# A change to a kernel

A Trainium2 kernel in raw Bass. Each change is traced through the code before it is run; then its result is given, and at the end why.

## The inputs

From the reference program:

~~~python
D_MODEL = 1024
BATCH = 1
SEQ = 512
DEPTH = 2
N_A = DEPTH // 2
N_B = DEPTH - N_A
N_HEADS = 16
HEAD_DIM = D_MODEL // N_HEADS
CONV_W = 3
D_FF = 2816
Q_BLOCK = 128
EPS = 1e-6
DEPTH_2 = 1
GLA_HEADS = 4
GLA_DK = D_MODEL // 2 // GLA_HEADS
GLA_DV = D_MODEL // GLA_HEADS
GLA_QK_W = GLA_HEADS * GLA_DK
GLA_V_W = GLA_HEADS * GLA_DV
GLA_GATE_RANK = 16
GLA_GATE_NORMALIZER = 16.0
GLA_LOG_GATE_MIN = -0.5
GLA_CHUNK = 64
SWA_HEADS = 8
SWA_KV_HEADS = 2
SWA_HEAD_DIM = 128
SWA_Q_W = SWA_HEADS * SWA_HEAD_DIM
SWA_KV_W = SWA_KV_HEADS * SWA_HEAD_DIM
SWA_WINDOW = 128
SWA_BLOCK = 128
ROPE_THETA = 10000.0
D_FF_2 = -(-8 * D_MODEL // (3 * 256)) * 256
NORM_EPS = 1e-6
IN_SPLITS = (GLA_QK_W, GLA_QK_W, GLA_V_W, GLA_V_W, GLA_GATE_RANK, GLA_GATE_RANK,
             SWA_Q_W, SWA_KV_W, SWA_KV_W, D_MODEL, D_MODEL)
D_IN = sum(IN_SPLITS)
_drawn_inputs = setup_inputs
def setup_inputs(seed=0):
    out = dict(first_inputs(seed))
    for name, value in second_inputs(seed + 1).items():
        if name != "x":
            out[name + "_2"] = value
    return out
def setup_inputs(seed=0):
    import zlib
    import numpy as np
    out = dict(_drawn_inputs(seed))
    spreads = {}
    factors = {'attn_norm': 2.751,
     'ffn_norm': 4.208,
     'kv_norm': 8.0,
     'k_norm': 8.0,
     'q_norm': 8.0,
     'norm_mix_g_2': 4.615,
     'gla_gate_bias_fwd_2': 8.0,
     'gla_gate_up_bwd_2': 2.685,
     'gla_gate_bias_bwd_2': 64.0,
     'gla_out_norm_g_2': 27.096,
     'swa_q_norm_g_2': 23.423,
     'swa_k_norm_g_2': 23.124,
     'swa_sinks_2': 8.0,
     'norm_ffn_g_2': 16.435}
    for name, (base, spread) in spreads.items():
        noise = np.random.default_rng([zlib.crc32(name.encode()), seed]).standard_normal(out[name].shape)
        drawn = base * np.exp(spread * noise) if base else spread * noise
        out[name] = __import__('jax').numpy.asarray(drawn.astype(out[name].dtype))
    for name, factor in factors.items():
        out[name] = (out[name] * factor).astype(out[name].dtype)
    return out
~~~

## The kernel

This version passes the check below. Parts that the changes do not touch are left out, as marked.

~~~python
from contextlib import ExitStack
import numpy as np
import concourse.bass as bass
from concourse import mybir
F32 = mybir.dt.float32
F32R = mybir.dt.float32r
BF16 = mybir.dt.bfloat16
ACT = mybir.ActivationFunctionType
ALU = mybir.AluOpType
AX = mybir.AxisListType
P = 128
S = 512
D = 1024
KT = D // P
TB = S // P
FF = 2816
FT = FF // P
EPS = 1e-6
NEG = -1e30
HEADS = 16
HD = D // HEADS
PAIRS = HEADS // 2
# ... lines 23 to 42 left out
    def __init__(self, stream, ring, iters, units, first=0):
        self.first = first
# ... lines 45 to 54 left out
    def unit(self, i, j):
        return i * self.U + (self.base + j)
    def slot(self, j):
        return (j + self.first) % self.ring
# ... lines 59 to 67 left out
        self.engine, self.sem = engine, sem
# ... lines 69 to 84 left out
    def link(self, ins):
        self.n += 1
        ins.then_inc(self.sem, 1)
        self.engine.wait_ge(self.sem, self.value())
def loop(engine, iters, body, steps=None, start=0):
# ... lines 90 to 103 left out
def build(nc, T, out):
    with ExitStack() as ctx:
        sems = {}
        def sem(name):
            if name not in sems:
                sems[name] = ctx.enter_context(nc.semaphore(name))
            return sems[name]
        LINE = 512
        pos = [(nc.sbuf_base + 31) // 32 * 32]
        def at(name, shape, dt, offset=None):
            size = int(np.prod(shape[1:])) * (2 if dt == BF16 else 4)
            if offset is None:
                offset = pos[0]
                pos[0] += (size + 31) // 32 * 32
            return nc.alloc_sbuf_tensor_at(name, shape, dt, offset=offset)
        IDF = at("IDF", [P, P], F32)
        ONE = at("ONE", [P, P], F32)
        TINY = at("TINY", [P, 80], F32)
        MASKW = at("MASKW", [P, 3 * P], BF16)
        MUPPER, MCAUSAL = MASKW[:, 0:P], MASKW[:, 2 * P:3 * P]
        PRM = at("PRM", [P, N_PRM], F32)
# ... lines 125 to 135 left out
        XH = at("XH", [P, KT, S], F32R)
        XL = at("XL", [P, KT, S], F32R)
# ... lines 138 to 142 left out
        RING = at("RING", [P, 4, 2, KT, P], F32R)
        WH, WL = [RING[:, s, 0] for s in range(4)], [RING[:, s, 1] for s in range(4)]
        W_at = [None] * 10
        W = [None] * 10
# ... lines 147 to 149 left out
        BIG = pos[0]
        KB = 1024
# ... lines 152 to 156 left out
        XIN = at("XIN", [P, TB, D], F32, BIG)
        PROW = at("PROW", [P, 3, P], F32, BIG + 16 * KB)
        CST = at("CST", [P, C_GF], F32, BIG + 18 * KB)
# ... lines 160 to 163 left out
        XSS, XR, XRR = [TINY[:, c:c + TB] for c in (48, 52, 56)]
# ... lines 165 to 168 left out
        X2H = at("X2H", [P, KT, S], F32R, BIG)
        X2L = at("X2L", [P, KT, S], F32R, BIG + 16 * KB)
# ... lines 171 to 177 stand in the diff
        PROB = [[at(f"PROB{h}{q}", [P, (q + 1) * P], F32, BIG + (72 + 5 * h) * KB + (0, 512, 1536, 3072)[q])
                 for q in range(TB)] for h in range(2)]
        PT = [[at(f"PT{h}{j}", [P, (TB - j) * P], F32, (W_at[3 + 3 * h], W_at[4 + 3 * h], W_at[5] + 1024 * h,
                                                        W_at[4 + 3 * h] + 1536)[j]) if j != 2 else None for j in range(TB)] for h in range(2)]
        PT2 = at("PT2", [P, S], F32, W_at[5])
# ... lines 183 to 198 stand in the diff
            return ((3 + h, 0), (5 + h, 0), (7, h * 2 * P), (5 + h, 3 * P))[j]
        YGH = at("YGH", [P, KT, S], F32R, BIG)
        YGL = at("YGL", [P, KT, S], F32R, BIG + 16 * KB)
# ... lines 202 to 207 left out
        VG = [at(f"VG{k}", [P, TB, 2 * P], F32, BIG + (68, 52)[k] * KB) for k in range(2)]
        QS = [at(f"QS{k}", [P, S], F32, BIG + (72, 56)[k] * KB) for k in range(2)]
        KS = [at(f"KS{k}", [P, S], F32, BIG + (74, 58)[k] * KB) for k in range(2)]
        ON = at("ON", [P, TB, 2 * P], F32, BIG + 60 * KB)
        SD = [at(f"SD{d}", [P, NCH - 1, 2 * P], F32, BIG + (76 + 3 * d) * KB) for d in range(2)]
        SC = at("SC", [P, S], F32, BIG + 83 * KB)
        KTF = at("KTF", [P, S], F32, BIG + 85 * KB)
        QD = [at(f"QD{d}", [P, S], F32, W_at[3 + d]) for d in range(2)]
        KI = [at(f"KI{d}", [P, S], F32, W_at[5 + d]) for d in range(2)]
        KTT = [at(f"KTT{d}", [P, S], F32, W_at[7 + d]) for d in range(2)]
# ... lines 218 to 256 left out
        PS = ctx.enter_context(nc.psum_tensor("PS", [P, 8, S], F32))
# ... lines 258 to 261 left out
        def wphase(ring, iters, units, first=0):
            return WeightPhase(stream, ring, iters, units, first)
# ... lines 264 to 268 left out
        kvf, qg, b_out = rows(T["w_kvf"]), rows(T["b_w_qg"][0]), rows(T["b_w_out"][0])
# ... lines 270 to 272 left out
        def ffn_phases(l):
# ... lines 274 to 279 left out
            return wphase(4, FT // 2, u), wphase(3, KT // 2, d)
        ph = {}
        ph["mix"] = wphase(3, KT, [(a_in, 0, KT, col(D)), (a_in, 0, KT, col(2 * D)), (a_in, 0, KT, col(0))])
        ph["mix_out"] = wphase(4, 2, square_units(a_out))
        ph["up0"], ph["down0"] = ffn_phases(0)
# ... lines 285 to 292 stand in the diff
        def columns(w, *starts):
            return [(w, 0, KT, lambda i, c=c: c) for c in starts]
        ph["gla"] = wphase(4, 1, [u for i in range(GH) for u in columns(
            w_in, G_Q + i * P, G_K + i * P, G_V + 2 * i * P, G_V + (2 * i + 1) * P, G_R + 2 * i * P, G_R + (2 * i + 1) * P)])
        ph["ga"] = wphase(4, 1, columns(w_in, *[GA + m * P for m in range(5)]))
        SWA_DOUBLES = (S_K, S_Q, S_Q + 2 * P, S_V, S_Q + 4 * P, S_Q + 6 * P)
        ph["swa"] = wphase(4, 1, columns(w_in, *[c + u * P for c in SWA_DOUBLES for u in range(2)]), first=2)
# ... lines 300 to 307 left out
        high_done, split_done, unit_done = sem("weights_high"), sem("weights_split"), sem("unit_done")
# ... lines 309 to 315 left out
        ORDER = {0: 0, 1: 1, 2: 2, 3: 3, 4: 4, 5: 5}
# ... lines 317 to 397 left out
        def _(pe):
            def unit(p, i, j, bank, xh, xl, first=True, last=True, ready=None):
                pe.wait_ge(split_done, p.unit(i, j) + 1)
                s, (_, k0, nk, _) = p.slot(j), p.units[j]
                for k in range(nk):
                    if ready:
                        pe.wait_ge(ready[0], ready[2] + ready[1] * (k0 + k + 1))
                    o = PS[:, bank, :]
                    pe.matmul(o, WH[s][:, k, :], xh[:, k0 + k, :], start=first and k == 0, stop=False)
                    pe.matmul(o, WH[s][:, k, :], xl[:, k0 + k, :], start=False, stop=False)
                    mm = pe.matmul(o, WL[s][:, k, :], xh[:, k0 + k, :], start=False, stop=last and k == nk - 1)
                mm.then_inc(unit_done, 1)
# ... lines 410 to 472 left out
                         [(sem("ffn_a"), (l + 1) * FT), (sem("ffn_g"), (l + 1) * FT)])
            def scores(p):
                pe.wait_ge(sem("k_feature"), p + 1)
                pe.wait_ge(sem("q_feature"), p + 1)
                if p > 0:
                    pe.wait_ge(sem("pt_a"), 3 * p)
                    pe.wait_ge(sem("pt_b"), 3 * p)
                    pe.wait_ge(sem("pt_2"), p)
                kf, qf = KQF[0][p % 2], KQF[1][p % 2]
                def product_of(h, q):
                    n, r = (q + 1) * P, slice(HD * h, HD * h + HD)
# ... lines 484 to 486 left out
                product_of(0, 3).then_inc(sem("scores_a3"), 1)
                product_of(1, 3).then_inc(sem("scores_b3"), 1)
                product_of(0, 1).then_inc(sem("scores_a1"), 1)
                product_of(1, 2)
# ... lines 491 to 496 stand in the diff
                for h in range(2):
                    pe.wait_ge(sem("prob"), (2 * p + h + 1) * TB)
                    for j in (0, 1, 3, 2):
                        bank, c = prob_place(h, j)
                        for q in range(j, TB):
                            tr = pe.transpose(PS[:, bank, c + (q - j) * P:c + (q - j + 1) * P],
                                              PROB[h][q][:, j * P:(j + 1) * P], IDF[:, :])
# ... lines 504 to 511 stand in the diff
                pe.wait_ge(sem("pt_a"), 3 * (p + 1))
                pe.wait_ge(sem("pt_b"), 3 * (p + 1))
                pe.wait_ge(sem("pt_2"), p + 1)
                for j in range(TB):
                    for h in range(2):
# ... lines 517 to 556 stand in the diff
                    mm.then_inc(sem("half_done"), 1)
            def gate_half(n, half):
                p, bank = ph["late"], n % 2
                s = p.slot(n)
# ... lines 561 to 567 stand in the diff
                    o = PS[:, bank, :]
                    pe.matmul(o, WH[s][:, k, :], XH[:, k, :], start=k == 0, stop=False)
                    pe.matmul(o, WH[s][:, k, :], XL[:, k, :], start=False, stop=False)
                    mm = pe.matmul(o, WL[s][:, k, :], XH[:, k, :], start=False, stop=k == KT - 1)
                if half:
                    mm.then_inc(unit_done, 1)
            def narrow_products(n, ready):
                pe.wait_ge(sem("narrow"), ready)
                for k in range(KT):
                    pe.wait_ge(sem("resid"), tiles(n) + k + 1)
                    r = k % 4 * NC
                    mm = pe.matmul(PS[r:r + NC, 4, :], NAR[:, k, :], XT[:, k, :], start=k < 4, stop=k >= 4,
                                   skip_group_check=True)
                    if k >= 4:
                        mm.then_inc(sem("narrow_sum"), 1)
# ... lines 583 to 585 left out
            def attention():
                p = ph["gate"]
                narrow_products(1, 1)
                unit(p, 0, 0, 0, XH, XL, ready=(sem("xld"), 1, scaled(1)))
                row_sums(1)
                unit(p, 0, 1, 1, XH, XL)
                unit(p, 0, 2, 2, XH, XL)
                fold(W[1][:, 0:S], 2)
                pe.wait_ge(sem("narrow"), 2)
                for t in range(TB):
                    tr = pe.transpose(PS[:, 5, t * P:(t + 1) * P], W[0][:, t * P:(t + 1) * P], IDF[:, :])
# ... lines 597 to 648 stand in the diff
            def half_unit(p, j, half, bank, xh, xl, free=None, ready=None):
                s, o = p.slot(j), PS[:, bank, :]
                if half == 0:
                    pe.wait_ge(split_done, p.unit(0, j) + 1)
                    if free:
                        pe.wait_ge(*free)
                for k in range(4 * half, 4 * half + 4):
# ... lines 656 to 659 left out
                    mm = pe.matmul(o, WL[s][:, k, :], xh[:, k, :], start=False, stop=k == KT - 1)
                if half:
                    mm.then_inc(unit_done, 1)
            def token_block(p, j, t, half_sem, free, bank=0):
                s = p.slot(j)
                if t == 0:
                    pe.wait_ge(split_done, p.unit(0, j + 1) + 1)
# ... lines 667 to 670 left out
                for k in range(KT):
                    pe.matmul(o, XH[:, k, c], RING[:, s:s + 2, 0, k, :], start=k == 0, stop=False)
                    pe.matmul(o, XH[:, k, c], RING[:, s:s + 2, 1, k, :], start=False, stop=False)
                    mm = pe.matmul(o, XL[:, k, c], RING[:, s:s + 2, 0, k, :], start=False, stop=k == KT - 1)
# ... lines 675 to 694 left out
                        pe.wait_ge(sem("token_scale"), 2)
# ... lines 696 to 1003 left out
        def _(act):
            steps = Steps(act, sem("act_step"))
            link = steps.link
            def rsqrt(v, r, rr, ready, value, done):
                act.wait_ge(ready, value)
                link(act.activation(r, v, ACT.Ln))
                link(act.activation(r, r, ACT.Exp, scale=-0.5))
                act.activation(rr, r, ACT.Square).then_inc(done, 1)
            def norm(n):
                rsqrt(W[4][:, 0:S], W[5][:, 0:S], W[6][:, 0:S], sem("nv"), ORDER[n] + 2, sem("nrr"))
            def residual(n, iters, tpi, gains):
                def body(i):
                    for t in range(tpi):
# ... lines 1017 to 1023 left out
                        act.activation(W[2 + t % 2][:, 0:S], tile(XT, m), ACT.Square).then_inc(sem("sq"), 1)
                        for xh, _, row in gains:
                            act.activation(tile(xh, m), tile(XT, m), ACT.Copy,
                                           scale=column(PRM, m + row)).then_inc(sem("xhd"), 1)
                if gains:
                    loop(act, iters, body, steps)
            def ffn(l, n, conv, gains):
                norm(n)
                def body(i):
                    for q in range(2):
# ... lines 1034 to 1037 left out
                        act.wait_ge(sem("ffn_h"), m + l * FT + 1)
                        act.wait_ge(sem("prm_ready"), 4)
# ... lines 1040 to 1079 stand in the diff
                    act.wait_ge(sem("score_max"), p * NS + k + 1)
                    pr, c = PROB[h][q][:, :], 4 * h + q
                    act.activation(pr, pr, ACT.Exp, bias=NEGM[:, c:c + 1], scale=-1.0,
                                   accum_out=RS[:, c:c + 1]).then_inc(sem("exp"), 1)
            def scale_probs(p, h):
                act.wait_ge(sem("sums_inverted"), 2 * p + h + 1)
                for head, q in SOFT:
                    if head == h:
                        c = 4 * h + q
                        act.activation(PROB[h][q][:, :], PROB[h][q][:, :], ACT.Copy,
                                       scale=RINV[:, c:c + 1]).then_inc(sem("prob"), 1)
            def turned_probs(p):
                if p > 0:
                    act.wait_ge(sem("weighed"), p * 2 * TB)
                for j, done in ((0, 1), (1, 3), (3, 3)):
                    act.wait_ge(sem("prob_t"), 2 * p * TB + done)
                    bank, c = prob_place(0, j)
                    act.copy(PT[0][j][:, :], PS[:, bank, c:c + (TB - j) * P]).then_inc(sem("pt_a"), 1)
                act.wait_ge(sem("prob_t"), 2 * (p + 1) * TB)
                act.copy(PT2[:, :], PS[:, 7, :]).then_inc(sem("pt_2"), 1)
            def load_cums(p):
                for h in range(2):
                    if p > 0:
                        act.wait_ge(sem("score_max"), (p - 1) * NS + NS - 1 + h)
                    act.dma_start(CUM[h], cums[2 * p + h, :].partition_broadcast(P)).then_inc(sem("cums_loaded"), 16)
            def high_out(m):
# ... lines 1106 to 1108 left out
                    act.wait_ge(sem("o_read"), m + 1)
                if m == 0:
                    act.wait_ge(unit_done, ph["quads"].unit(0, 23) + 1)
                act.copy(OH[:, m, :], OF[:, m, :]).then_inc(sem("o_high"), 1)
            def sigmoid(n):
                to = [OF[:, m, :] for m in (0, 1, 2, 3, 6, 7)] + [t[:, :] for t in SGT]
                act.wait_ge(sem("g_evicted"), n + 1)
                act.activation(to[n], to[n], ACT.Sigmoid).then_inc(sem("gate"), 1)
            def attention():
                act.wait_ge(sem("resid"), tiles(1) + KT)
                for m in range(KT):
                    act.activation(X2H[:, m, :], XT[:, m, :], ACT.Copy,
                                   scale=PRM[:, R_KV + m:R_KV + m + 1]).then_inc(sem("x2_high"), 1)
                norm(1)
                sigmoid(0)
                sigmoid(1)
                act.wait_ge(sem("fg_z"), 1)
                link(act.activation(W[2][:, 0:S], W[1][:, 0:S], ACT.Abs))
                link(act.activation(W[2][:, 0:S], W[2][:, 0:S], ACT.Exp, scale=-1.0))
                act.activation(W[2][:, 0:S], W[2][:, 0:S], ACT.Ln, bias=ONEC).then_inc(sem("fg_sp"), 1)
                sigmoid(2)
                sigmoid(3)
# ... lines 1131 to 1186 stand in the diff
                            high_out(m)
            def gla_gates(first, last):
                for k in range(first, last):
# ... lines 1190 to 1193 left out
                    link(act.activation(sp, ZC[k][:, :], ACT.Abs))
# ... lines 1195 to 1382 left out
            rsqrt(XSS, XR, XRR, sem("nv"), 1, sem("nrr"))
# ... lines 1384 to 1405 left out
        def _(dve):
            steps = Steps(dve, sem("dve_step"))
            link = steps.link
            def newton(v, r, rr, ready, value, out_, signal=None):
                dve.wait_ge(ready, value)
                link(dve.scalar_tensor_tensor(v, v, -0.5, rr, ALU.mult, ALU.mult))
                ins = dve.scalar_tensor_tensor(out_, v, 1.5, r, ALU.add, ALU.mult)
                if signal is None:
                    link(ins)
                else:
                    ins.then_inc(signal, 1)
            def norm(n, between=None):
                dve.wait_ge(sem("nsum"), ORDER[n] + 2)
                dve.tensor_scalar(W[4][:, 0:S], PS[:, 7, :], 1.0 / D, EPS, ALU.mult, ALU.add).then_inc(sem("nv"), 1)
                if between:
                    between()
                newton(W[4][:, 0:S], W[5][:, 0:S], W[6][:, 0:S], sem("nrr"), ORDER[n] + 2, W[0][:, 0:S])
# ... lines 1423 to 1488 left out
            def scores_max(p, first, last):
# ... lines 1490 to 1494 left out
                for k in range(first, last):
# ... lines 1496 to 1498 left out
                        dve.wait_ge(sem(("scores_a3", "scores_b3")[k]), p + 1)
                    else:
                        dve.wait_ge(sem("scores_rest"), 2 * (p + 1))
                    dve.wait_ge(sem("cum_masked"), NS * p + k + 1)
                    bank, at_ = score_place(h, q)
                    dve.tensor_tensor_reduce(PROB[h][q][:, :], PS[:, bank, at_:at_ + n], CUM[h][:, 0:n], -1.0, 3.0e38,
                                             ALU.add, ALU.min, NEGM[:, c:c + 1]).then_inc(sem("score_max"), 1)
# ... lines 1506 to 1508 left out
            def invert_sums(p, h):
                dve.wait_ge(sem("exp"), p * NS + NS - 1 + h)
                dve.reciprocal(RINV[:, 4 * h:4 * h + 4], RS[:, 4 * h:4 * h + 4]).then_inc(sem("sums_inverted"), 1)
            def turned_probs(p):
                if p > 0:
                    dve.wait_ge(sem("weighed"), p * 2 * TB)
                for j, done in ((0, 1), (1, 3), (3, 3)):
# ... lines 1516 to 1538 stand in the diff
                    ins = dve.tensor_copy(OF[:, p, :], PS[:, 2, :])
                else:
                    dve.wait_ge(sem("gate"), p + 1 if p < 4 else p - 1)
                    ins = dve.tensor_tensor(OF[:, p, :], PS[:, 2, :], OF[:, p, :], ALU.mult)
                ins.then_inc(sem("o_read"), 1)
            def take_gate(n):
                to = [OF[:, m, :] for m in (0, 1, 2, 3, 6, 7)] + [t[:, :] for t in SGT]
                if n < 4:
                    dve.wait_ge(unit_done, ph["gate"].unit(0, n) + 1)
                else:
                    dve.wait_ge(unit_done, ph["late"].unit(0, n - 4) + 1)
                dve.tensor_tensor(to[n], PS[:, n if n < 4 else n % 2, :], W[0][:, 0:S], ALU.mult).then_inc(sem("g_evicted"), 1)
            def late_gate(m):
                dve.wait_ge(sem("gate"), 3 + m)
                dve.wait_ge(sem("o_read"), m + 1)
                dve.tensor_tensor(OF[:, m, :], OF[:, m, :], SGT[m - 4][:, :], ALU.mult).then_inc(sem("o_gated"), 1)
            def low_out(m):
                dve.wait_ge(sem("o_high"), m + 1)
                dve.tensor_tensor(OL[:, m, :], OF[:, m, :], OH[:, m, :].bitcast(F32), ALU.subtract).then_inc(sem("o_low"), 1)
            def attention():
                def second_low(first, last):
                    for m in range(first, last):
                        dve.wait_ge(sem("x2_high"), m + 1)
# ... lines 1562 to 1622 stand in the diff
                        late_gate(5)
# ... lines 1624 to 1632 left out
            def cumulate(k):
# ... lines 1634 to 1638 left out
                dve.tensor_tensor_scan(o, RESET[:, :], lg, 0.0, ALU.mult, ALU.add).then_inc(sem("g_cum"), 1)
# ... lines 1640 to 1722 left out
                dve.scalar_tensor_tensor(EPS_R3, EPS_R3, EPS, EPS_R3, ALU.mult, ALU.mult).then_inc(sem("token_scale"), 1)
# ... lines 1724 to 1959 left out
            dve.tensor_scalar(XSS, XSS, 1.0 / D, EPS, ALU.mult, ALU.add).then_inc(sem("nv"), 1)
# ... lines 1961 to 2054 left out
    half = P // 2
# ... lines 2056 to 2073 left out
~~~

## The check

Each version is built for the chip and then run in the instruction-level simulator with its race detector on. The run must end, and the outputs must be finite and agree with the reference within bounds. A version can fail by a data race, a semaphore race, a deadlock, NaN or inf, wrong values, a read of memory that it has not written, or a refusal by the build. The simulator fills memory that was never written with NaN and refuses most reads of bytes that still belong to an earlier tile.

## Change 1, to the kernel above

~~~diff
--- before.py
+++ after.py
@@ -171,7 +171,12 @@
         OH = at("OH", [P, KT, S], F32R, BIG)
         OL = at("OL", [P, KT, S], F32R, BIG + 16 * KB)
         OF = at("OF", [P, KT, S], F32, BIG + 32 * KB)
-        KQN = [at(n, [P, TB, 2 * P], F32, BIG + (48 + 4 * k) * KB) for k, n in enumerate(("KN", "QN"))]
+        HSQ = at("HSQ", [P, S], F32, BIG + 48 * KB)
+        HSQH = at("HSQH", [P, S], F32R, BIG + 50 * KB)
+        HSQL = at("HSQL", [P, S], F32R, BIG + 52 * KB)
+        EPSF = at("EPSF", [P, S], F32, BIG + 54 * KB)
+        ONE64 = at("ONE64", [P, P], F32R, BIG + 84 * KB)
+        HRRF = at("HRRF", [P, S], F32, BIG + 86 * KB)
         KQF = [[at(f"{n}{b}", [P, S], F32, BIG + (56 + 4 * k + 2 * b) * KB) for b in range(2)]
                for k, n in enumerate(("KF", "QF"))]
         VF = [at(f"VF{b}", [P, TB, 2 * P], F32, BIG + (64 + 4 * b) * KB) for b in range(2)]
@@ -183,16 +188,13 @@
         for h in range(2):
             PT[h][2] = PT2[:, h * 2 * P:(h + 1) * 2 * P]
         SGT = [at(f"SGT{k}", [P, S], F32, BIG + (82 + 2 * k) * KB) for k in range(2)]
-        SQT = W[2][:, 0:S]
+        HVF, HRF = W[1][:, 0:S], W[2][:, 0:S]
         NAR = at("NAR", [P, KT, NC], F32, W_at[7])
         FOLD = at("FOLD", [P, P], F32, W_at[7] + KB)
         CUM = [W[8][:, 0:S], W[9][:, 0:S]]
         RT, EPS_R = TINY[:, 0:TB], TINY[:, TB:2 * TB]
-        VAR, HR, HRR = [TINY[:, 8 * (k + 1):8 * (k + 2)].rearrange("p (t h) -> p t h", t=2) for k in range(3)]
         SOFT = [(h, q) for q in (3, 2, 1, 0) for h in range(2)]
         NS = len(SOFT)
-        def chunk_index(n):
-            return 4 * (n // 6) + n % 6
         def score_place(h, q):
             return ((5 + h, 3 * P), (7, h * 2 * P), (5 + h, 0), (3 + h, 0))[q]
         def prob_place(h, j):
@@ -285,8 +287,16 @@
         G_FIRST = [0, 1, 2, 3]
         G_LAST = [6, 7, 4, 5]
         ph["gate"] = wphase(4, 1, [(qg, 0, KT, lambda i, m=m: D + m * P) for m in G_FIRST])
-        ph["quads"] = wphase(4, 1, [(w, 0, KT, lambda i, c=c + (2 * n + u) * P: c) for n in range(4)
-                                    for w, c in ((kvf, 0), (qg, 0), (kvf, D)) for u in range(2)])
+        HEAD_UNITS = [("k", 0), ("q", 0), ("v", 0), ("v", 1), ("k", 1)]
+        for p in range(PAIRS - 1):
+            if p % 2 == 0:
+                HEAD_UNITS += [("q", p + 1), ("k", p + 2), ("q", p + 2)] if p < PAIRS - 2 else [("q", p + 1)]
+            else:
+                HEAD_UNITS += [("v", p + 1), ("v", p + 2), ("k", p + 2)]
+        ph["quads"] = wphase(4, 1, [(qg if part == "q" else kvf, 0, KT, lambda i, c=(D if part == "v" else 0) + m * P: c)
+                                    for part, m in HEAD_UNITS])
+        def head_unit(part, m):
+            return HEAD_UNITS.index((part, m))
         ph["late"] = wphase(4, 1, [(qg, 0, KT, lambda i, m=m: D + m * P) for m in G_LAST])
         ph["attn_out"] = wphase(4, 2, square_units(b_out))
         ph["up1"], ph["down1"] = ffn_phases(1)
@@ -491,6 +501,8 @@
                 product_of(0, 2)
                 pe.wait_ge(sem("scores_a1"), p + 1)
                 product_of(1, 1)
+                if p == 0:
+                    pe.wait_ge(sem("v_ready"), 2)
                 product_of(0, 0).then_inc(sem("scores_rest"), 1)
                 product_of(1, 0).then_inc(sem("scores_rest"), 1)
             def turn(p):
@@ -504,8 +516,8 @@
                         tr.then_inc(sem("prob_t"), 1)
             def weigh(p):
                 pe.wait_ge(sem("v_ready"), 2 * (p // 2 + 1))
-                if p < PAIRS - 1:
-                    pe.wait_ge(sem("q_feature"), p + 2)
+                if p == 0:
+                    pe.wait_ge(sem("g_evicted"), 3)
                 else:
                     pe.wait_ge(sem("o_read"), p)
                 v = VF[p // 2 % 2]
@@ -517,40 +529,48 @@
                         c = (p % 2 * 2 + h) * HD
                         pe.matmul(PS[HD * h:HD * h + HD, 2, j * P:S], v[:, j, c:c + HD], PT[h][j][:, :], start=j == 0,
                                   stop=j == TB - 1, skip_group_check=True).then_inc(sem("weighed"), 1)
-            def feature_major(k, p):
-                quad, pair = divmod(p, 2)
-                pe.wait_ge(sem(("k_normed", "q_normed")[k]), 2 * (quad + 1))
-                if k == 0:
-                    if p >= 2:
-                        pe.wait_ge(sem("o_read"), p - 1)
+            def head_half(n, half):
+                p, bank = ph["quads"], n % 2
+                j = head_unit("kq"[bank], n // 2)
+                s = p.slot(j)
+                if half == 0:
+                    pe.wait_ge(split_done, p.unit(0, j) + 1)
+                    if n < 2:
+                        pe.wait_ge(sem("g_evicted"), n + 1)
+                    elif n % 4 == 0 or n < 4:
+                        pe.wait_ge(sem("var"), n - 1)
                     else:
-                        pe.wait_ge(sem("g_evicted"), 4)
-                else:
-                    pe.wait_ge(sem("k_feature"), p + 1)
-                for t in range(TB):
-                    tr = pe.transpose(PS[:, 2, t * P:(t + 1) * P], KQN[k][:, t, pair * P:(pair + 1) * P], IDF[:, :])
-                tr.then_inc(sem(("k_turned", "q_turned")[k]), 1)
-            def token_piece(quad, part, t):
+                        pe.wait_ge(sem("v_ready"), n // 4 * 2 + (1 if n % 4 == 2 else 2))
+                xh, xl = (X2H, X2L) if bank == 0 else (XH, XL)
+                for k in range(4 * half, 4 * half + 4):
+                    o = PS[:, bank, :]
+                    pe.matmul(o, WH[s][:, k, :], xh[:, k, :], start=k == 0, stop=False)
+                    pe.matmul(o, WH[s][:, k, :], xl[:, k, :], start=False, stop=False)
+                    mm = pe.matmul(o, WL[s][:, k, :], xh[:, k, :], start=False, stop=k == KT - 1)
+                if half:
+                    mm.then_inc(unit_done, 1)
+            def head_sums(n):
+                pe.wait_ge(sem("sq_split"), 2 * n + 2)
+                pe.matmul(PS[:, n % 2, :], ONE64[:, :], HSQH[:, :], start=True, stop=False)
+                pe.matmul(PS[:, n % 2, :], ONE64[:, :], HSQL[:, :], start=False, stop=True).then_inc(sem("sq_sum"), 1)
+            def value_piece(quad, t):
                 p = ph["quads"]
-                j = quad * 6 + part * 2
+                j = head_unit("v", 2 * quad)
                 s = p.slot(j)
-                xh, xl = (XH, XL) if part == 1 else (X2H, X2L)
-                bank, half = t // 2, t % 2
+                bank, half = (3 if quad == 0 else 0) + t // 2, t % 2
                 if t == 0:
                     pe.wait_ge(split_done, p.unit(0, j + 1) + 1)
                 if half == 0:
-                    n = quad * 3 + part
-                    if n == 0:
-                        pe.wait_ge(sem("g_evicted"), 1 + bank)
-                    else:
-                        quad_, part_ = divmod(n - 1, 3)
-                        pe.wait_ge(sem(("k_normed", "q_normed", "v_ready")[part_]), 2 * quad_ + bank + 1)
+                    if quad > 0:
+                        pe.wait_ge(sem("var"), 4 * quad + 1 + bank)
+                    elif t == 0:
+                        pe.wait_ge(sem("g_evicted"), 4)
                 o = PS[:, bank, half * 2 * P:(half + 1) * 2 * P].rearrange("p (a n) -> p a n", a=2)
                 for k in range(KT):
                     c = slice(t * P, (t + 1) * P)
-                    pe.matmul(o, xh[:, k, c], RING[:, s:s + 2, 0, k, :], start=k == 0, stop=False)
-                    pe.matmul(o, xh[:, k, c], RING[:, s:s + 2, 1, k, :], start=False, stop=False)
-                    mm = pe.matmul(o, xl[:, k, c], RING[:, s:s + 2, 0, k, :], start=False, stop=k == KT - 1)
+                    pe.matmul(o, X2H[:, k, c], RING[:, s:s + 2, 0, k, :], start=k == 0, stop=False)
+                    pe.matmul(o, X2H[:, k, c], RING[:, s:s + 2, 1, k, :], start=False, stop=False)
+                    mm = pe.matmul(o, X2L[:, k, c], RING[:, s:s + 2, 0, k, :], start=False, stop=k == KT - 1)
                 if t == TB - 1:
                     mm.then_inc(unit_done, 2)
                 elif half:
@@ -561,7 +581,7 @@
                 if half == 0:
                     pe.wait_ge(split_done, p.unit(0, n) + 1)
                     if n < 2:
-                        pe.wait_ge(sem("v_ready"), 6 + n + 1)
+                        pe.wait_ge(sem("var"), 15 + n)
                     else:
                         pe.wait_ge(sem("g_evicted"), 4 + n - 1)
                 for k in range(4 * half, 4 * half + 4):
@@ -597,52 +617,56 @@
                 tr.then_inc(sem("scale_t"), 1)
                 unit(p, 0, 3, 3, XH, XL)
                 pe.wait_ge(sem("x2_low"), KT)
-                for part in range(2):
-                    for t in range(TB):
-                        token_piece(0, part, t)
-                for t in range(TB):
-                    token_piece(0, 2, t)
-                    if t % 2 == 0:
-                        feature_major(t // 2, 0)
+                for n in range(2):
+                    head_half(n, 0)
+                    head_half(n, 1)
+                head_sums(0)
+                value_piece(0, 0)
+                head_sums(1)
+                for t in range(1, TB):
+                    value_piece(0, t)
+                head_half(2, 0)
+                head_half(2, 1)
                 for p in range(PAIRS):
-                    quad = p // 2 + 1
+                    k_next, q_next = 2 * p + 2, 2 * p + 3
                     scores(p)
+                    if p % 2 == 1 and p < PAIRS - 1:
+                        head_sums(k_next)
                     if p > 0:
                         weigh(p - 1)
                     if p == PAIRS - 1:
+                        gate_half(1, 1)
                         gate_half(2, 0)
                         gate_half(2, 1)
+                        turn(p)
                         gate_half(3, 0)
+                        gate_half(3, 1)
+                    elif p % 2 == 0:
+                        head_sums(k_next)
+                        head_half(q_next, 0)
+                        head_half(q_next, 1)
+                        if p < PAIRS - 2:
+                            head_half(k_next + 2, 0)
+                            head_half(k_next + 2, 1)
+                            head_sums(q_next)
+                            turn(p)
+                            head_half(q_next + 2, 0)
+                            head_half(q_next + 2, 1)
+                        else:
+                            gate_half(0, 0)
+                            gate_half(0, 1)
+                            head_sums(q_next)
+                            turn(p)
+                            gate_half(1, 0)
+                    else:
+                        quad = p // 2 + 1
+                        value_piece(quad, 0)
+                        head_sums(q_next)
+                        for t in range(1, TB):
+                            value_piece(quad, t)
                         turn(p)
-                        gate_half(3, 1)
-                    elif quad == 4:
-                        gate_half(0, 0)
-                        feature_major(0, p + 1)
-                        gate_half(0, 1)
-                        feature_major(1, p + 1)
-                        gate_half(1, 0)
-                        turn(p)
-                        gate_half(1, 1)
-                    elif p % 2 == 0:
-                        token_piece(quad, 0, 0)
-                        feature_major(0, p + 1)
-                        token_piece(quad, 0, 1)
-                        feature_major(1, p + 1)
-                        token_piece(quad, 0, 2)
-                        turn(p)
-                        token_piece(quad, 0, 3)
-                        token_piece(quad, 1, 0)
-                        token_piece(quad, 1, 1)
-                    else:
-                        token_piece(quad, 1, 2)
-                        token_piece(quad, 1, 3)
-                        token_piece(quad, 2, 0)
-                        token_piece(quad, 2, 1)
-                        turn(p)
-                        feature_major(0, p + 1)
-                        token_piece(quad, 2, 2)
-                        feature_major(1, p + 1)
-                        token_piece(quad, 2, 3)
+                        head_half(k_next + 2, 0)
+                        head_half(k_next + 2, 1)
                 weigh(PAIRS - 1)
                 residual(ph["attn_out"], 2, 1, OH, OL, (sem("o_low"), 1, 0),
                          [(sem("g_evicted"), 7), (sem("g_evicted"), 8)])
@@ -1040,40 +1064,32 @@
                         act.copy(tile(HH, m), g[:, 0:S]).then_inc(sem("ffn_high"), 1)
                 loop(act, FT // 2, body, steps)
                 residual(n + 1, KT // 2, 2, gains)
-            def chunk_done(n):
-                part, c = divmod(n, 2)
+            def head_square(n):
+                part, pair = n % 2, n // 2
+                act.wait_ge(unit_done, ph["quads"].unit(0, head_unit("kq"[part], pair)) + 1)
+                act.wait_ge(sem("sq_split"), 2 * n)
+                act.activation(HSQ[:, :], PS[:, part, :], ACT.Square).then_inc(sem("squared"), 1)
+                if pair >= 2:
+                    act.wait_ge(sem("scores_rest"), 2 * (pair - 1))
+                act.copy(KQF[part][pair % 2][:, :], PS[:, part, :]).then_inc(sem("head_raw"), 1)
+                act.wait_ge(sem("squared"), n + 1)
+                if n > 0:
+                    act.wait_ge(sem("sq_sum"), n)
+                act.copy(HSQH[:, :], HSQ[:, :]).then_inc(sem("sq_split"), 1)
+            def head_rsqrt(n):
+                rsqrt(HVF, HRF, HRRF[:, :], sem("var"), n + 1, sem("var_rr"))
+            def values(quad, c):
                 if c:
-                    act.wait_ge(unit_done, ph["quads"].unit(0, 2 * part + 1) + 1)
+                    act.wait_ge(unit_done, ph["quads"].unit(0, head_unit("v", 2 * quad + 1)) + 1)
                 else:
-                    act.wait_ge(sem("half_done"), part + 1)
-            def chunk_square(n):
-                k = chunk_index(n)
-                chunk_done(n)
-                if k > 0:
-                    act.wait_ge(sem("sums_read"), k)
-                act.activation(SQT, PS[:, n % 2, :], ACT.Square).then_inc(sem("squared"), 1)
-            def chunk_rsqrt(n):
-                k = chunk_index(n)
-                rsqrt(VAR, HR, HRR, sem("var"), k + 1, sem("var_rr"))
-            def chunk_values(n):
-                quad, c = n // 6, n % 2
-                chunk_done(n)
+                    act.wait_ge(sem("half_done"), quad + 1)
                 if quad >= 2:
                     act.wait_ge(sem("weighed"), (2 * quad - 2) * 2 * TB)
                 for t in range(2):
-                    cp = act.activation(VF[quad % 2][:, 2 * c + t, :], PS[:, c, t * 2 * P:(t + 1) * 2 * P], ACT.Copy,
+                    cp = act.activation(VF[quad % 2][:, 2 * c + t, :], PS[:, (3 if quad == 0 else 0) + c,
+                                                                         t * 2 * P:(t + 1) * 2 * P], ACT.Copy,
                                         scale=RT[:, 2 * c + t:2 * c + t + 1])
                 cp.then_inc(sem("v_ready"), 1)
-            def feature_copy(k, p):
-                act.wait_ge(sem(("k_turned", "q_turned")[k]), p + 1)
-                if p >= 2:
-                    act.wait_ge(sem("scores_rest"), 2 * (p - 1))
-                to = KQF[k][p % 2][:, :]
-                if k == 0:
-                    cp = act.copy(to, PS[:, 2, :])
-                else:
-                    cp = act.activation(to, PS[:, 2, :], ACT.Copy, scale=PRM[:, R_QN:R_QN + 1])
-                cp.then_inc(sem(("k_feature", "q_feature")[k]), 1)
             def exps(p, first, last):
                 for k in range(first, last):
                     h, q = SOFT[k]
@@ -1131,56 +1147,49 @@
                 act.preload_act_table_set("natural_log_exp_and_others")
                 act.wait_ge(sem("fg_c"), 1)
                 act.dma_start(cums[:, :], W[4][P - HEADS:P, 0:S]).then_inc(sem("cums_stored"), 16)
-                for n in range(4):
-                    chunk_square(n)
-                    chunk_rsqrt(n)
-                    if n == 0:
-                        act.wait_ge(sem("cums_stored"), 16)
-                        load_cums(0)
-                feature_copy(0, 0)
-                chunk_values(4)
-                feature_copy(1, 0)
-                chunk_values(5)
+                head_square(0)
+                act.wait_ge(sem("cums_stored"), 16)
+                load_cums(0)
+                head_square(1)
+                head_rsqrt(0)
+                head_rsqrt(1)
+                values(0, 0)
+                values(0, 1)
                 for p in range(PAIRS):
-                    n = 6 * (p // 2 + 1)
-                    exps(p, 0, 5)
-                    if p % 2 == 1 and p < 6:
-                        chunk_rsqrt(n + 2)
-                    exps(p, 5, NS)
+                    k_next, q_next = 2 * p + 2, 2 * p + 3
+                    if p < PAIRS - 1:
+                        head_square(k_next if p % 2 == 0 else q_next)
+                    if p == PAIRS - 1:
+                        exps(p, 0, NS)
+                    else:
+                        first = 5 if p % 2 == 0 else 2
+                        exps(p, 0, first)
+                        head_rsqrt(k_next)
+                        exps(p, first, NS)
                     if p % 2 == 0:
-                        feature_copy(0, p + 1)
+                        head_square(q_next)
                     scale_probs(p, 0)
                     scale_probs(p, 1)
                     if p < PAIRS - 1:
                         load_cums(p + 1)
                     if p % 2 == 0:
-                        if p < 6:
-                            chunk_square(n)
-                        feature_copy(1, p + 1)
-                        if p < 6:
-                            chunk_rsqrt(n)
+                        head_rsqrt(q_next)
+                        turned_probs(p)
+                        if p < PAIRS - 2:
+                            head_square(k_next + 2)
                         else:
                             sigmoid(4)
-                        turned_probs(p)
-                        if p < 6:
-                            chunk_square(n + 1)
-                            chunk_rsqrt(n + 1)
-                            chunk_square(n + 2)
-                        else:
                             for m in range(4):
                                 high_out(m)
-                            sigmoid(5)
-                    elif p < 6:
-                        chunk_square(n + 3)
-                        chunk_rsqrt(n + 3)
+                    elif p < PAIRS - 1:
+                        values(p // 2 + 1, 0)
+                        head_rsqrt(q_next)
                         turned_probs(p)
-                        chunk_values(n + 4)
-                        feature_copy(0, p + 1)
-                        feature_copy(1, p + 1)
-                        chunk_values(n + 5)
+                        values(p // 2 + 1, 1)
                     else:
+                        sigmoid(5)
+                        turned_probs(p)
                         sigmoid(6)
-                        turned_probs(p)
                         high_out(4)
                         sigmoid(7)
                         for m in range(5, 8):
@@ -1516,23 +1525,21 @@
                     dve.wait_ge(sem("prob_t"), (2 * p + 1) * TB + done)
                     bank, c = prob_place(1, j)
                     dve.tensor_copy(PT[1][j][:, :], PS[:, bank, c:c + (TB - j) * P]).then_inc(sem("pt_b"), 1)
-            def chunk_sums(n):
-                k = chunk_index(n)
-                eps = EPS_R[:, 2 * (n % 2):2 * (n % 2) + 2].unsqueeze(2).to_broadcast([P, 2, 4])
-                dve.wait_ge(sem("squared"), k + 1)
-                dve.tensor_reduce(VAR, SQT.rearrange("p (t h c) -> p t h c", t=2, h=4), AX.X, ALU.add).then_inc(sem("sums_read"), 1)
-                dve.wait_ge(sem("sums_read"), k + 1)
-                dve.scalar_tensor_tensor(VAR, VAR, 1.0 / HD, eps, ALU.mult, ALU.add).then_inc(sem("var"), 1)
-            def chunk_norm(n):
-                quad, part, c = n // 6, n % 6 // 2, n % 2
-                k = 4 * quad + 2 * part + c
-                newton(VAR, HR, HRR, sem("var_rr"), k + 1, HR)
-                if quad > 0:
-                    dve.wait_ge(sem(("k_turned", "q_turned")[part]), 2 * quad)
-                dve.tensor_tensor(KQN[part][:, 2 * c:2 * c + 2, :].rearrange("p t (h c) -> p t h c", h=4),
-                                  PS[:, c, :].rearrange("p (t h c) -> p t h c", t=2, h=4),
-                                  HR.unsqueeze(3).to_broadcast([P, 2, 4, HD]),
-                                  ALU.mult).then_inc(sem(("k_normed", "q_normed")[part]), 1)
+            def head_low(n):
+                dve.wait_ge(sem("sq_split"), 2 * n + 1)
+                dve.tensor_tensor(HSQL[:, :], HSQ[:, :], HSQH[:, :].bitcast(F32), ALU.subtract).then_inc(sem("sq_split"), 1)
+            def head_mean(n):
+                dve.wait_ge(sem("sq_sum"), n + 1)
+                dve.scalar_tensor_tensor(HVF, PS[:, n % 2, :], 1.0 / HD, EPSF[:, :], ALU.mult, ALU.add).then_inc(sem("var"), 1)
+            def head_norm(n):
+                part, pair = n % 2, n // 2
+                newton(HVF, HRF, HRRF[:, :], sem("var_rr"), n + 1, HRF)
+                f = KQF[part][pair % 2][:, :]
+                dve.wait_ge(sem("head_raw"), n + 1)
+                if part == 0:
+                    dve.tensor_tensor(f, f, HRF, ALU.mult).then_inc(sem("k_feature"), 1)
+                else:
+                    dve.scalar_tensor_tensor(f, f, PRM[:, R_QN:R_QN + 1], HRF, ALU.mult, ALU.mult).then_inc(sem("q_feature"), 1)
             def take_out(p):
                 dve.wait_ge(sem("weighed"), (p + 1) * 2 * TB)
                 if p in (4, 5):
@@ -1562,61 +1569,76 @@
                         dve.scalar_tensor_tensor(X2L[:, m, :], XT[:, m, :], PRM[:, R_KV + m:R_KV + m + 1],
                                                  X2H[:, m, :].bitcast(F32), ALU.mult, ALU.subtract).then_inc(sem("x2_low"), 1)
                 second_low(0, 2)
-                norm(1, lambda: second_low(2, 4))
+                def beside_norm():
+                    dve.wait_ge(sem("nv"), ORDER[1] + 2)
+                    dve.tensor_scalar(EPSF[:, :], W[4][:, 0:S], EPS, None, ALU.mult)
+                    second_low(2, 4)
+                norm(1, beside_norm)
                 dve.wait_ge(sem("narrow_sum"), 4)
                 dve.tensor_tensor(W[1][:, 0:S], PS[:, 4, :], W[0][:, 0:S], ALU.mult).then_inc(sem("narrow"), 1)
                 second_low(4, KT)
+                link(dve.memset(ONE64[:, :].bitcast(F32), 0.0))
+                for r in (slice(0, HD), slice(HD, P)):
+                    dve.memset(ONE64[r, r].bitcast(F32), 1.0)
                 take_gate(0)
                 take_gate(1)
                 dve.wait_ge(sem("narrow_sum"), 5)
                 dve.tensor_scalar(W[1][:, 0:S], PS[:, 6, :], PRM[:, R_BF:R_BF + 1], None, ALU.add).then_inc(sem("fg_z"), 1)
                 link(dve.memset(W[5][:, 0:S], 1.0))
                 dve.wait_ge(sem("scale_t"), 1)
-                link(dve.tensor_copy(RT, PS[:, 5, 0:S:P]))
-                link(dve.reciprocal(EPS_R, RT))
-                dve.scalar_tensor_tensor(EPS_R, EPS_R, EPS, EPS_R, ALU.mult, ALU.mult).then_inc(sem("token_scale"), 1)
+                dve.tensor_copy(RT, PS[:, 5, 0:S:P]).then_inc(sem("token_scale"), 1)
                 dve.wait_ge(sem("fg_sp"), 1)
                 link(dve.scalar_tensor_tensor(W[3][:, 0:S], W[1][:, 0:S], 0.0, W[2][:, 0:S], ALU.min, ALU.subtract))
                 dve.tensor_tensor_scan(W[4][:, 0:S], W[5][:, 0:S], W[3][:, 0:S], 0.0, ALU.mult, ALU.subtract).then_inc(sem("fg_c"), 1)
                 take_gate(2)
                 take_gate(3)
-                dve.wait_ge(sem("token_scale"), 1)
-                for n in range(4):
-                    chunk_sums(n)
-                    chunk_norm(n)
+                head_low(0)
+                head_mean(0)
+                head_low(1)
+                head_norm(0)
+                head_mean(1)
+                head_norm(1)
                 for p in range(PAIRS):
-                    n = 6 * (p // 2 + 1)
-                    if p % 2 == 1 and p < 6:
-                        chunk_sums(n + 2)
-                    scores_max(p, 0, 5)
-                    if p % 2 == 1 and p < 6:
-                        chunk_norm(n + 2)
-                    scores_max(p, 5, NS)
+                    k_next, q_next = 2 * p + 2, 2 * p + 3
+                    if p == PAIRS - 1:
+                        scores_max(p, 0, NS)
+                    elif p % 2 == 0:
+                        scores_max(p, 0, 2)
+                        head_low(k_next)
+                        scores_max(p, 2, 5)
+                        head_mean(k_next)
+                        scores_max(p, 5, NS)
+                    else:
+                        scores_max(p, 0, 2)
+                        head_mean(k_next)
+                        head_low(q_next)
+                        scores_max(p, 2, 5)
+                        head_norm(k_next)
+                        scores_max(p, 5, NS)
+                        head_mean(q_next)
                     if p > 0:
                         take_out(p - 1)
                     invert_sums(p, 0)
                     invert_sums(p, 1)
                     if p % 2 == 0:
-                        if p < 6:
-                            chunk_sums(n)
-                            chunk_norm(n)
+                        head_norm(k_next)
+                        head_low(q_next)
+                        head_mean(q_next)
+                        turned_probs(p)
+                        head_norm(q_next)
+                        if p < PAIRS - 2:
+                            head_low(k_next + 2)
                         else:
                             take_gate(4)
-                        turned_probs(p)
-                        if p < 6:
-                            chunk_sums(n + 1)
-                            chunk_norm(n + 1)
-                        else:
                             for m in range(4):
                                 low_out(m)
-                            take_gate(5)
-                    elif p < 6:
-                        chunk_sums(n + 3)
-                        chunk_norm(n + 3)
+                    elif p < PAIRS - 1:
+                        head_norm(q_next)
                         turned_probs(p)
                     else:
+                        take_gate(5)
+                        turned_probs(p)
                         take_gate(6)
-                        turned_probs(p)
                         late_gate(4)
                         low_out(4)
                         take_gate(7)
~~~

### Trace

1. The hunks in order.
- Buffers: KQN goes. HSQ (BIG+48 KB), HSQH (+50), HSQL (+52), EPSF (+54), ONE64 (+84, 512 bytes) and HRRF (+86 to +88) come in. HVF is W[1] and HRF is W[2]. VAR, HR, HRR, SQT and `chunk_index` go.
- Weights: `ph["quads"]` is reordered by HEAD_UNITS.
- PE `scores`: a `v_ready` wait of 2 inside p == 0. `weigh`: new wait at p == 0, `g_evicted` 3.
- PE: `feature_major` and `token_piece` become `head_half`, `head_sums` (banks 0, 1) and `value_piece` (banks 3, 4 for quad 0, else 0, 1). The late gates wait on `var`. The main schedule is rewritten.
- ACT: `head_square`, `head_rsqrt`, `values` and a new schedule.
- DVE: `head_low`, `head_mean`, `head_norm`, EPSF, the ONE64 memsets and a new schedule.

2. Memory. KQF takes +56 to +64, VF +64 to +72, PROB +72 to +82, SGT +82 to +86. HSQ to EPSF fill +48 to +56, just above OF, and do not overlap them. ONE64 shares bytes with SGT[1], first written by `take_gate(7)` at p = 7. The last ONE64 read is `head_sums(15)` at p = 6, and `head_mean(15)` on DVE waits for `sq_sum` 16 before that. Closed. HRRF ends 1 KB above KTF, the highest end printed. The buffers of lines 152 to 156 are left out, so the total cannot be formed.

3. Unit list. The first five entries are k0 0, q0 1, v0 2, v1 3, k1 4. Then p=0 gives q1 5, k2 6, q2 7; p=1 gives v2 8, v3 9, k3 10; p=2 gives q3 11, k4 12, q4 13; p=3 gives v4 14, v5 15, k5 16. The rest follows up to q7 at 23, 24 units as before. `RING[:, s:s + 2]` needs a slot of at most 2: v0 is 2, v2 is 0, v4 is 2, v6 (20) is 0. PE consumes k0, q0, v0/v1, k1, q1, k2, q2, v2/v3, k3, in list order. Closed.

4. HSQ chain. `head_square(n)` waits `sq_split` 2n, so both readers of the old HSQ are done. The HSQH copy waits `squared` n+1 and `sq_sum` n and raises `sq_split` to 2n+1. `head_low` waits for that and raises it to 2n+2. `head_sums` waits 2n+2. The two incrementing engines alternate under these waits, so no wait is met by the wrong increment. The raw copy from the bank precedes the HSQH copy in ACT's FIFO, so `head_sums` may overwrite the bank.

5. EPSF and ONE64. The old term was EPS times the square of 1/r per token, and W[4] holds mean + EPS at `nv`, which equals it. EPSF reads W[4] before `newton` rewrites it on the same engine, and linked instructions follow before `head_mean(0)`. ONE64 is linked between the zero fill and the two 64-partition blocks of ones, and `head_low(0)` comes later on DVE before PE reads. The memsets write through `.bitcast(F32)` into an F32R tile. The values 0 and 1 are exact; whether the builder objects to such a producer, the Trainium skill does not say.

6. Scratch. W[1] and W[2] are last read by the `link`ed DVE instruction writing W[3], before `head_mean(0)`. Each `head_mean(n)` follows `head_norm(n-1)` on DVE, so the single HVF, HRF and HRRF are reused in order.

7. Banks 3 and 4 at p = 0. `value_piece(0, t)` fills `3 + t // 2`, and ACT reads them in `values(0, 0)` and `values(0, 1)`. `score_place(h, 3)` is `(3 + h, 0)`, so `product_of(0, 3)` overwrites bank 3 whole. Does anything hold it back? `scores(0)` waits `k_feature` 1 and `q_feature` 1. The latter comes from `head_norm(1)`, which waits `var_rr` 2 from `head_rsqrt(1)`, issued before `values` on ACT. `head_half(2, 0)` waits `var` 1. The new `pe.wait_ge(sem("v_ready"), 2)` stands only before `product_of(0, 0)`, after both q = 3 products. On the printed lines the ACT reads and the PE write are unordered. By rough times ACT needs four 256-column copies while DVE does three 512-column operations before `q_feature`, so the reads probably finish in time. Lines 484 to 486 are left out. This is an ordering fault whose report depends on the detector.

8. Waits of `head_half`, with real numbers. Each must free bank n % 2.
- n = 2: `n < 4`, `var` 1, raised by `head_mean(0)`. Good.
- n = 3: `var` 2, `head_mean(1)`. Good.
- n = 4: `n % 4 == 0`, `var` 3, `head_mean(2)`, fed by `head_sums(2)` issued just before. Good.
- n = 5: 5 % 4 is 1 and 5 is not below 4, so the else branch: `n // 4 * 2 + (1 if n % 4 == 2 else 2)` = 2 + 2 = 4. PE waits `v_ready` 4.
- n = 6: `v_ready` 3, and n = 7: `v_ready` 4. Both follow `value_piece(1, ...)`.

9. Can `v_ready` be 4 when n = 5 is issued? At p = 0, q_next is 3, and PE issues `head_half(3, ...)`, `head_half(4, ...)`, `head_sums(3)`, `turn(0)`, then `head_half(q_next + 2, 0)`, which is n = 5. `v_ready` is raised once by each `values(quad, c)`, so quad 0 gives 2. The third needs `values(1, 0)`, which waits `half_done` quad + 1 = 2. That comes from `value_piece(1, 1)`, issued by PE at p = 1, behind the blocked wait. `values(1, 1)` also needs unit_done of v3, again later PE work. The old late gates waited `v_ready` 7 and 8, matching four quads of two, so the count leaves no spare increments.

10. PE therefore stops with `v_ready` at 2. ACT finishes what p = 0 allows and stops in `head_square(5)`, in its p = 1 pass if not earlier, because unit q2 never completes. No engine can raise `v_ready`, on any schedule. The same formula repeats at n = 9, wanting `v_ready` 6 before `value_piece(2, ...)`.

11. Late gates: `var` 15 and 16 belong to `head_mean(14)` and `head_mean(15)`, both raised before those halves are needed. Closed.

12. Weighing. The `v_ready` 4 wait of `head_half(5, 0)` is a certain cycle: PE waits for an increment that depends on its own later instructions. The bank 3 overwrite in `scores(0)` lies earlier in the program and lacks an ordering edge. It is the main rival if the detector stops there first, but its accesses probably do not overlap in time. The forecast is a hang at the end of PE's p = 0 pass.

Verdict before the run: it deadlocks (chance of passing: 2 in 100).

### Result

The version failed with a data race.

~~~text
PsumBankConflict: PSUM bank conflict (core 0): PE WRITE(PS) and the earlier Activation READ(PS) both use PSUM bank 3, partitions 0-31, and nothing orders them: the earlier instruction is Activation instruction #149 and engine PE is only synchronized with Activation instructions through #147.
Prior Instruction I-10652 : ACT Activation out=[dt.float32@VF0_101_set+256:[[1024, 128], [1, 256]]] in=[dt.float32@PS_set+1792:[[4096, 128], [1, 256]], 0, dt.float32@TINY_51_set+1:[[80, 128], [1, 1]], 0] func=ActivationFunctionType.Copy  update:S[v_ready]++1
Current Instruction I-4333 :  PE Matmult wait:S[q_feature]>=1 out=[dt.float32@PS_set+1536:[[4096, 128], [1, 512]]] in=[dt.float32@KF0_97_set:[[512, 64], [1, 512]], dt.float32@QF0_99_set+384:[[512, 64], [1, 128]]] start_tensor_calc=True stop_tensor_calc=True tile_size=(64, 128) tile_position=(0, 0)  update:S[scores_a3]++1
~~~

## Trying a fix

Trace steps 7 and 9 already found both faults. PE's bank 3 write, signalling `scores_a3`, passes ACT #149, the `v_ready` read in `values(0, 0)`: the wait must precede the q = 3 products. `head_half(5)` needs `var` 4, not `v_ready` 4; n = 9 and 13 likewise.

~~~diff
--- before.py
+++ after.py
@@ -483,4 +483,6 @@
                          [(sem("ffn_a"), (l + 1) * FT), (sem("ffn_g"), (l + 1) * FT)])
             def scores(p):
+                if p == 0:
+                    pe.wait_ge(sem("v_ready"), 2)
                 pe.wait_ge(sem("k_feature"), p + 1)
                 pe.wait_ge(sem("q_feature"), p + 1)
@@ -502,6 +504,4 @@
                 pe.wait_ge(sem("scores_a1"), p + 1)
                 product_of(1, 1)
-                if p == 0:
-                    pe.wait_ge(sem("v_ready"), 2)
                 product_of(0, 0).then_inc(sem("scores_rest"), 1)
                 product_of(1, 0).then_inc(sem("scores_rest"), 1)
@@ -538,5 +538,5 @@
                     if n < 2:
                         pe.wait_ge(sem("g_evicted"), n + 1)
-                    elif n % 4 == 0 or n < 4:
+                    elif n % 4 < 2 or n < 4:
                         pe.wait_ge(sem("var"), n - 1)
                     else:
~~~

Both `values(0, c)` reads now precede any score in banks 3 and 4, and they need only PE work already issued. For n = 5, 9 and 13 the bank's last reader is `head_mean(n - 2)`, which raises `var` to n - 1 after `head_sums(n - 2)`, issued before that half. Counts for n = 6, 7, 10, 11, 14 and 15 stay right. The remaining risk is a later fault that the early stop hid, such as a left-out wait on a removed semaphore or a bound on values. Chance of passing: 84 in 100.

The patched version passed the check.

The run confirms the two mends together, though neither was tested alone, and the patched version was not run on a chip. The patch cures both faults. It orders slightly more than the race needs: `product_of(0, 3)` fills bank 3, which `v_ready` 1 already frees, yet it waits for 2, the count that bank 4 needs.

## Why change 1 failed

The deciding rule, in the message and in the Trainium skill's PSUM page, is that two engines on one bank and quadrant must be ordered. On a chip an overlap raises `PSUM_COLLISION` and can spoil the read, and an early write would replace the values. For the wait of n = 5 the rule is that an engine cannot wait for a count that its own later work must bring about.

In the passing kernel ACT read values only from banks 0 and 1. DVE's gate read of bank 3 was covered by `pe.wait_ge(sem("g_evicted"), 4)`.

The trace in hindsight. The forecast of a hang was wrong, though step 7 had the reported fault: "the ACT reads and the PE write are unordered". The error is its next move and step 12. Step 7 estimated that the copies "probably finish in time", and step 12 ranked the race below the hang because the accesses "probably do not overlap in time". The detector asks for an ordering edge, so rough durations could not excuse the pair.

Program order settled the ranking. `scores(0)` comes before `head_sums(2)`, `head_half(3, ...)`, `turn(0)` and the blocked `head_half(5, 0)`, so the race is met first on every schedule.

The second fault of steps 8 to 10 recounts correctly. The hang itself was not run, because the race stopped the only run that had it. The patched version removes it: `elif n % 4 < 2 or n < 4:` sends n = 5 to `var` 4, and the untouched formula still gives `v_ready` 3 and 4 for n = 6 and 7.

To carry over. When a change moves a result to a PSUM bank that another product also fills, follow the semaphore chain from the last read of that bank to the first matmul into it, and count a missing edge as a fault whatever the estimated timing. Between a missing edge and a later deadlock, program order on the engine that meets both tells which is reported first, provided that the other engine's access does not itself depend on the blocked wait.
